# A change to a kernel

A Trainium2 kernel in raw Bass. Each change is traced through the code before it is run; then its result is given, and at the end why.

## The inputs

From the reference program:

~~~python
D_MODEL = 1024
BATCH = 1
SEQ = 512
DEPTH = 2
N_HEADS = 16
HEAD_DIM = D_MODEL // N_HEADS
D_FF = -(-8 * D_MODEL // (3 * 256)) * 256
N_A_LAYERS = DEPTH // 2
N_B_LAYERS = DEPTH - N_A_LAYERS
BLOCK = 128
ROPE_THETA = 10000.0
NORM_EPS = 1e-6
DILATED_BRANCHES = ((128, 1), (512, 4), (2048, 16))
DEPTH_2 = 1
HG_HEADS = 4
HG_KDIM = 128
HG_VDIM = 128
HG_KWIDTH = HG_HEADS * HG_KDIM
HG_WIDTH = HG_HEADS * HG_VDIM
DA_HEADS = 4
DA_HEAD_DIM = 64
DA_WIDTH = DA_HEADS * 2 * DA_HEAD_DIM
MIX_WIDTH = HG_WIDTH + DA_WIDTH
IN_SIZES = (HG_KWIDTH, HG_KWIDTH, HG_WIDTH, HG_WIDTH, DA_WIDTH, DA_WIDTH, DA_WIDTH)
IN_WIDTH = sum(IN_SIZES)
D_FF_2 = -(-8 * D_MODEL // (3 * 256)) * 256
CHUNK = 64
Q_BLOCK = 128
EPS = 1e-6
N_MOD = 6
_drawn_inputs = setup_inputs
def setup_inputs(seed=0):
    out = dict(first_inputs(seed))
    for name, value in second_inputs(seed + 1).items():
        if name != "x":
            out[name + "_2"] = value
    return out
def setup_inputs(seed=0):
    import zlib
    import numpy as np
    out = dict(_drawn_inputs(seed))
    spreads = {}
    factors = {'norm_mix': 3.272,
     'norm_kv': 8.0,
     'norm_ffn': 2.922,
     'norm_final': 2.708,
     'b_ada_2': 4.443,
     'norm1_w_2': 7.539,
     'hgrn_gnorm_w_2': 8.0,
     'diff_lambda_k1_2': 4.634,
     'diff_lambda_q2_2': 64.0,
     'diff_lambda_k2_2': 64.0,
     'diff_subln_w_2': 64.0,
     'norm2_w_2': 8.0,
     'final_norm_w_2': 7.678}
    for name, (base, spread) in spreads.items():
        noise = np.random.default_rng([zlib.crc32(name.encode()), seed]).standard_normal(out[name].shape)
        drawn = base * np.exp(spread * noise) if base else spread * noise
        out[name] = __import__('jax').numpy.asarray(drawn.astype(out[name].dtype))
    for name, factor in factors.items():
        out[name] = (out[name] * factor).astype(out[name].dtype)
    return out
~~~

## The kernel

This version passes the check below. Parts that the changes do not touch are left out, as marked.

~~~python
from contextlib import ExitStack
import concourse.bass as bass
import numpy as np
from concourse import mybir
P = 128
S = 512
D = 1024
KT = D // P
NB = S // P
F = 2816
FT = F // P
PAIRS = 8
HG = 4
EPS = 1e-6
UNIT = KT * P
KIB = 1024
F32 = mybir.dt.float32
F32R = mybir.dt.float32r
BF16 = mybir.dt.bfloat16
U8 = mybir.dt.uint8
ALU = mybir.AluOpType
ACT = mybir.ActivationFunctionType
AX_X = mybir.AxisListType.X
EXP_LN = "natural_log_exp_and_others"
LEVELS = (64, 32, 16, 8, 4, 2, 1)
OFF = (0, 512, 1024, 896)
TRI = 1280
VEC = {}
# ... lines 29 to 35 left out
NVEC = _at
class Since:
    def __init__(self, sem, base):
        self.sem, self.base = sem, base
def wait(eng, signal, value):
    if isinstance(value, int) and value <= 0:
        return
    if isinstance(signal, Since):
        eng.wait_ge(signal.sem, value + signal.base)
    else:
        eng.wait_ge(signal, value)
class Units:
    def __init__(self, weights, count, body, ring, before, used, widths=None):
        self.weights, self.count, self.body, self.ring = weights, count, body, ring
        self.first, self.used = before, list(used)
        self.widths = widths or [KT] * body
        self.last = False
    def per(self, slot):
        return sum(1 for j in range(self.body) if j % self.ring == slot)
    def after(self):
        return (self.first + self.count * self.body,
                [n + self.count * self.per(s) for s, n in enumerate(self.used)])
    def number(self, t, j):
        return t * self.body + (self.first + j)
    def slot(self, j):
        return j % self.body % self.ring
    def landings(self, t, j):
        s = self.slot(j)
        return t * (16 * self.per(s)) + 16 * (self.used[s] + j // self.ring + 1)
def build(nc, a, out):
    ctx = ExitStack()
    with ctx:
        base = -(-nc.sbuf_base // 64) * 64
        top = [base]
        def place(name, shape, dtype, at=None):
            size = int(np.prod(shape[1:])) * {F32: 4, F32R: 4, BF16: 2, U8: 1}[dtype]
            size = -(-size // 32) * 32
            if at is None:
                at, top[0] = top[0], top[0] + size
            t = nc.alloc_sbuf_tensor_at(name, shape, dtype, offset=at)
            return t
        def sem(name):
            return ctx.enter_context(nc.semaphore(name))
# ... lines 79 to 107 left out
        def layout(at0):
            at = [at0]
            def put(name, shape, dtype):
                size = int(np.prod(shape[1:])) * {F32: 4, F32R: 4, BF16: 2, U8: 1}[dtype]
                where[name] = at[0]
                t = place(name, shape, dtype, at[0])
                at[0] += -(-size // 32) * 32
                assert at[0] <= nc.sbuf_usable_end, (name, at[0], nc.sbuf_usable_end)
                return t
            return put
# ... lines 118 to 142 left out
        yl = put("yl", [P, KT, S], F32R)
        sine = put("sine", [P, S], F32)
        qrot = put("qrot", [P, S], F32)
        krot = put("krot", [P, S], F32)
# ... lines 147 to 174 left out
        bias_now = put("bias_now", [P, S], F32)
        oraw = put("oraw", [P, S], F32)
        onew = put("onew", [P, S], F32)
        xin = layout(region)("xin", [P, NB, D], F32)
        ps = ctx.enter_context(nc.psum_tensor("ps", [P, 8, S], F32))
        tri_ps = [ps[:, 3 * i:3 * i + 3, :].rearrange("p b n -> p (b n)")[:, 0:TRI] for i in range(2)]
        landed = [sem(f"landed{i}") for i in range(4)]
        hi_done = sem("hi_done")
        lo_done = sem("lo_done")
        mm_done = sem("mm_done")
        phases = []
        before, used = 0, [0] * 4
        for name, count, body, ring in (("qkv", 8, 3, 3), ("o_a", 2, 4, 4), ("gu0", 11, 4, 4), ("down0", 4, 6, 3),
                                        ("qkvb", 8, 3, 3), ("o_b", 2, 4, 4), ("gu1", 11, 4, 4), ("down1", 4, 6, 3),
                                        ("recur", 4, 4, 4), ("diff", 4, 3, 3), ("mix", 2, 4, 4),
                                        ("gu2", 11, 4, 4), ("down2", 4, 6, 3)):
            widths = [8, 8, 6, 8, 8, 6] if name.startswith("down") else None
            u = Units(a[name], count, body, ring, before, used, widths)
            before, used = u.after()
            phases.append(u)
            u.name = name
        phases[-1].last = True
        U = {u.name: u for u in phases}
        def swap_halves(sp, s, t, i):
            sp.wait_ge(s.out, 3 * t + (i + 1))
            for part in range(4):
                there, here = 32 * part, 32 * (part ^ 1)
                sp.dma_start(crossed[i][there:there + 32, :], tmp[i][here:here + 32, :]).then_inc(s.swapped[i], 16)
        def load_units(sp, at1):
            for u in phases:
                def one(t, j):
                    wait(sp, lo_done, u.number(t, j) - 2)
                    k = u.widths[j]
                    if u.widths[-1] < KT:
                        m, c = j // 3, 8 * (j % 3)
                        src = u.weights[t * 2 + m, :, c * P:(c + k) * P]
                    else:
                        src = u.weights[t * u.body + j, :, :]
                    sp.dma_start(raw[:, u.slot(j), 0:k * P], src).then_inc(landed[u.slot(j)], 16)
                start = 0
                if u.name == "qkvb":
                    for t in range(u.count):
                        one(t, 0)
                        if t >= 2:
                            swap_halves(sp, at1, t - 2, 1)
                        one(t, 1)
                        one(t, 2)
                        if t >= 1:
                            swap_halves(sp, at1, t - 1, 0)
                    continue
                if u.first == 0 or u.name == "o_b":
                    for j in range(u.body):
                        if u.name == "o_b" and j == 1:
                            swap_halves(sp, at1, PAIRS - 2, 1)
                        if u.name == "o_b" and j == 3:
                            for i in range(2):
                                swap_halves(sp, at1, PAIRS - 1, i)
                            sp.wait_ge(at1.peaked, 2 * PAIRS)
                            sp.wait_ge(at1.cosined, 2 * PAIRS)
# ... lines 234 to 238 left out
        def ahead(u, t, j, end):
            if end and u.last and j + 2 >= u.body:
                return None
            return (t, j + 2) if j + 2 < u.body else (t + 1, j + 2 - u.body)
        def split_hi(act, u, pos):
            if pos is None:
                return
            t, j = pos
            s, n = u.slot(j), u.widths[j] * P
            act.wait_ge(landed[s], u.landings(t, j))
            wait(act, mm_done, u.number(t, j) - 2)
            act.activation(whi[:, s, 0:n], raw[:, s, 0:n], ACT.Copy).then_inc(hi_done, 1)
        def split_lo(eng, u, pos, in_turn=False):
            if pos is None:
                return
            t, j = pos
            s, n = u.slot(j), u.widths[j] * P
            eng.wait_ge(hi_done, u.number(t, j) + 1)
            if in_turn:
                eng.wait_ge(lo_done, u.number(t, j))
            eng.tensor_tensor(wlo[:, s, 0:n], raw[:, s, 0:n], whi[:, s, 0:n].bitcast(F32),
                              ALU.subtract).then_inc(lo_done, 1)
# ... lines 261 to 276 left out
        def hold(eng, signal, value):
            wait(eng, signal, value)
            if not isinstance(value, int):
                eng.sem_inc(held[eng], 1)
        def column(name, k, n=1):
            at = VEC[name][0]
            return vec[:, bass.ds(k + at, n)] if not isinstance(k, int) else vec[:, at + k:at + k + n]
# ... lines 284 to 294 left out
            def __init__(self, summed=True, scaled=True):
                (self.h_new,
                 self.x_hi,
                 self.x_lo,
                 self.squared,
                 self.added,
                 self.total,
                 self.root,
                 self.rstd,
                 ) = (Since(s, n) for s, n in zip(Residual.sems, Residual.counts))
                more = (KT * summed, KT * scaled, KT * scaled, KT, KT + 1, 1, 2, 4)
                Residual.counts = [n + m for n, m in zip(Residual.counts, more)]
# ... lines 307 to 310 left out
        def residual_hi(act, r, m, gain):
            if not isinstance(m, int) or m >= 2:
                wait(act, r.added, m)
            hold(act, r.h_new, m + 1)
            if gain is None:
                return
            act.activation(xh[:, m], h[:, m], ACT.Copy, scale=column(gain, m)).then_inc(r.x_hi.sem, 1)
        def residual_sq(act, r, m, par):
            act.activation(sq[par][:, :], h[:, m], ACT.Square).then_inc(r.squared.sem, 1)
        def residual_lo(dve, r, m, gain):
            if gain is None:
                return
            wait(dve, r.x_hi, m + 1)
            dve.scalar_tensor_tensor(xl[:, m], h[:, m], column(gain, m), xh[:, m].bitcast(F32),
                                     ALU.mult, ALU.subtract).then_inc(r.x_lo.sem, 1)
        def pool_squares(pool, r, prior, ada=None):
            def load_ada(start, stop):
                for n in range(24 * ada + start, 24 * ada + min(stop, 24)):
                    wait(pool, ada_sum, n - 1)
                    pool.dma_start(ada_w[n % 2], a["ada"][n, :, :]).then_inc(ada_in[n % 2], 16)
            if ada is not None:
                wait(pool, (f0, f1)[ada].lo, FT)
                load_ada(0, 2)
            if prior is not None:
                wait(pool, prior.total, 1)
            pool.memset(sqsum[:, :], 0.0).then_inc(r.added.sem, 1)
            for m in range(KT):
                if ada is not None:
                    load_ada(3 * m + 2, 3 * m + 5)
                wait(pool, r.squared, m + 1)
                wait(pool, r.added, m + 1)
                pool.tensor_tensor(sqsum[:, :], sqsum[:, :], sq[m % 2][:, :], ALU.add).then_inc(r.added.sem, 1)
        def total(pe, r, bank):
            wait(pe, r.added, KT + 1)
            pe.matmul(ps[:, bank], ones[:, :], sqsum[:, :], start=True, stop=True).then_inc(r.total.sem, 1)
        def root(act, r):
            wait(act, r.rstd, 1)
            act.activation(tmp[3][:, :], var[:, :], ACT.Ln).then_inc(r.root.sem, 1)
            wait(act, r.root, 1)
            act.activation(tmp[4][:, :], tmp[3][:, :], ACT.Exp, scale=-0.5).then_inc(r.root.sem, 1)
        def refine(dve, r, bank, dst=None):
            refine_var(dve, r, bank)
            refine_rest(dve, r, dst)
        def refine_var(dve, r, bank):
            wait(dve, r.total, 1)
            dve.tensor_scalar(var[:, :], ps[:, bank], 1.0 / D, EPS, ALU.mult, ALU.add).then_inc(r.rstd.sem, 1)
        def refine_rest(dve, r, dst=None):
            dst = rstd if dst is None else dst
            wait(dve, r.root, 2)
            wait(dve, r.rstd, 1)
            dve.tensor_tensor(var[:, :], var[:, :], tmp[4][:, :], ALU.mult).then_inc(r.rstd.sem, 1)
            wait(dve, r.rstd, 2)
            dve.scalar_tensor_tensor(var[:, :], var[:, :], -0.5, tmp[4][:, :], ALU.mult, ALU.mult)\
               .then_inc(r.rstd.sem, 1)
            wait(dve, r.rstd, 3)
            dve.scalar_tensor_tensor(dst[:, :], var[:, :], 1.5, tmp[4][:, :], ALU.add, ALU.mult)\
               .then_inc(r.rstd.sem, 1)
# ... lines 368 to 373 left out
        z_log = sem("z_log")
        stay_done = sem("stay_done")
        stay_cut = sem("stay_cut")
        stay_rest = sem("stay_rest")
        cum_done = sem("cum_done")
        w_done = sem("w_done")
        pv_done = sem("pv_done")
        o_hi = sem("o_hi")
        o_lo = sem("o_lo")
        class FeedForward:
            sems = [sem(f"ff_{n}") for n in ("gate", "up", "silu", "prod", "hi", "lo")]
            def __init__(self, before):
                (self.gate,
                 self.up,
                 self.silu,
                 self.prod,
                 self.hi, self.lo) = (Since(s, before * FT) for s in FeedForward.sems)
        f0, f1, f2 = FeedForward(0), FeedForward(1), FeedForward(2)
        class Softmax:
            def __init__(self, tag):
                self.loaded = sem(f"{tag}_loaded")
                self.out = sem(f"{tag}_out")
                self.turned = sem(f"{tag}_turned")
                self.tok = sem(f"{tag}_tok")
                self.swapped = [sem(f"{tag}_swapped{i}") for i in range(2)]
                self.sined = sem(f"{tag}_sined")
                self.cosined = sem(f"{tag}_cosined")
                self.roped = sem(f"{tag}_roped")
                self.scored = sem(f"{tag}_scored")
                self.masked = sem(f"{tag}_masked")
                self.peaked = sem(f"{tag}_peaked")
                self.exped = sem(f"{tag}_exped")
                self.shared = sem(f"{tag}_shared")
                self.scaled = sem(f"{tag}_scaled")
                self.mixed = sem(f"{tag}_mixed")
                self.flipped = sem(f"{tag}_flipped")
                self.flat = sem(f"{tag}_flat")
                self.pv = sem(f"{tag}_pv")
                self.hi = sem(f"{tag}_hi")
                self.lo = sem(f"{tag}_lo")
        at1, at2 = Softmax("at1"), Softmax("at2")
        class HeadNorm:
            sems = [sem(f"hn_{n}") for n in ("copied", "squared", "total", "steps", "root", "scaled", "hi", "lo")]
            def __init__(self, before):
                (self.copied,
                 self.squared,
                 self.total,
                 self.steps,
                 self.root,
                 self.scaled,
                 self.hi, self.lo) = (Since(s, before * n) for s, n in
                                      zip(HeadNorm.sems, (HG, HG, HG, 4 * HG, 2 * HG, HG, HG, HG)))
# ... lines 426 to 436 left out
        rc = {n: sem(f"rc_{n}") for n in (
            "loaded", "out_v", "out_a", "gate", "log", "scan", "turned", "tok", "copied_q", "copied_g", "clear",
            "diff", "abs", "exp", "klev", "qlev", "kch", "qch", "level", "pick", "cross", "crossed", "gained",
            "pv", "masks")}
        def leading(t):
            return isinstance(t, int) and t == 0
        def pipelined(eng, u, stage_a, stage_g, stage_b, count):
            stage_g(0)
            stage_a(0)
            stage_g(1)
            stage_b(0)
            with eng.Fori(1, count - 1) as i:
                stage_a(i)
                stage_g(i + 1)
                stage_b(i)
            stage_a(count - 1)
            stage_b(count - 1)
        def res_act(act, u, r, gain, rooted=True):
            per = 1 if u.body == 4 else 3
            def body(t, end=False):
                for j in range(u.body):
                    split_hi(act, u, ahead(u, t, j, end))
                    if j % per == per - 1:
                        m = t * (u.body // per) + (j // per)
                        residual_hi(act, r, m, gain)
                        residual_sq(act, r, m, (j // per) % 2)
# ... lines 463 to 520 left out
            def body(t):
                for j in range(4):
                    split_hi(act, u, ahead(u, t, j, False))
                    if j % 2:
                        i = j // 2
                        n = 2 * t + (i + 1)
                        wait(act, f.gate, n)
                        act.activation(tmp[i][:, :], tmp[i][:, :], ACT.Silu).then_inc(f.silu.sem, 1)
                        hold(act, f.prod, n)
                        act.activation(acth[:, 2 * t + i], tmp[2 + i][:, :], ACT.Copy).then_inc(f.hi.sem, 1)
# ... lines 531 to 557 left out
        def ffn_pe(pe, u, f, ready, behind_first=None):
            def body(t):
                for j in range(4):
                    wait(pe, f.up, 2 * t + (j // 2 - 1))
                    first = isinstance(t, int) and j == 0
                    product(pe, u, t, j, j, xh, xl, ready=ready if first else None)
                    if first and behind_first is not None:
                        total(pe, behind_first, 7)
            body(0)
            with pe.Fori(1, u.count) as t:
                body(t)
        def ada_product(dve, half, t, j):
            n, par = t * 6 + (24 * half + j), j % 2
            dve.wait_ge(ada_in[par], t * 48 + 16 * ((24 * half + j) // 2 + 1))
            w = ada_w[par]
            dve.tensor_tensor(w.rearrange("p (k c) -> p k c", k=KT), w.rearrange("p (k c) -> p k c", k=KT),
                              csil.unsqueeze(2).to_broadcast((P, KT, P)), ALU.mult).then_inc(ada_scaled, 1)
            dve.wait_ge(ada_scaled, n + 1)
            wait(dve, ada_done, n - 1)
            dve.reduce_sum(ada_part[par], w.rearrange("p (k c) -> p c k", k=KT), AX_X).then_inc(ada_sum, 1)
        def ada_tile(pe, half, t, j):
            pe.wait_ge(ada_sum, t * 6 + (24 * half + j + 1))
            pe.matmul(ps[:, 4, bass.ds(t * 6 + j, 1)], ada_part[j % 2], ones[:, 0:1], start=True, stop=True)\
              .then_inc(ada_done, 1)
        def ada_evac(dve, half):
            dve.wait_ge(ada_done, 24 * (half + 1))
            dve.tensor_tensor(mod[:, 24 * half:24 * half + 24], ps[:, 4, 0:24], column("b_ada", 24 * half, 24),
                              ALU.add).then_inc(ada_out, 1)
        def setup_act(act):
            act.activation(csil, column("c", 0, KT), ACT.Silu).then_inc(set_a, 1)
            act.preload_act_table_set(EXP_LN)
            act.wait_ge(set_v, 4)
            act.activation(work[:, 2:4], work[:, 0:2], ACT.Exp).then_inc(set_a, 1)
            act.wait_ge(set_v, 6)
            act.activation(work[:, 16:24], work[:, 8:16], ACT.Exp).then_inc(set_a, 1)
        def setup_dve(dve):
            n = [0]
            def step(ins):
                n[0] += 1
                ins.then_inc(set_v, 1)
                dve.wait_ge(set_v, n[0])
# ... lines 599 to 613 left out
        def own_squares_act(act, r, ready):
            for m in range(KT):
                act.wait_ge(ready, m + 1)
                wait(act, r.added, m)
                act.activation(sq[m % 2][:, :], h[:, m], ACT.Square).then_inc(r.squared.sem, 1)
        def modulate_dve(dve, key, scale, shift):
            for m in range(KT):
                if m >= 2:
                    dve.wait_ge(n_lo[key], m - 1)
                    dve.wait_ge(n_hi[key], m - 1)
                dve.scalar_tensor_tensor(tmp[m % 2][:, :], h[:, m], scale[:, m:m + 1], rstd[:, :],
                                         ALU.mult, ALU.mult).then_inc(n_scaled[key], 1)
                if m:
                    lower_dve(dve, key, shift, m - 1)
            lower_dve(dve, key, shift, KT - 1)
        def lower_dve(dve, key, shift, m):
            dve.wait_ge(n_hi[key], m + 1)
            dve.scalar_tensor_tensor(xl[:, m], tmp[m % 2][:, :], mod[:, shift + m:shift + m + 1],
                                     xh[:, m].bitcast(F32), ALU.add, ALU.subtract).then_inc(n_lo[key], 1)
        def modulate_act(act, key, shift):
            for m in range(KT):
                act.wait_ge(n_scaled[key], m + 1)
                act.activation(xh[:, m], tmp[m % 2][:, :], ACT.Identity,
                               bias=mod[:, shift + m:shift + m + 1]).then_inc(n_hi[key], 1)
        def soft_pe(pe, u, s, two, vt, q, k, vtk, pr, prt):
            def a_(t):
# ... lines 640 to 654 left out
                for b in range(NB):
                    mm = pe.transpose(ps[:, 7, b * P:(b + 1) * P], vt[:, b * P:(b + 1) * P], ident[:, :])
                mm.then_inc(s.turned, 1)
            def b_(t):
                last = isinstance(t, int) and t == u.count - 1
# ... lines 660 to 687 left out
        def soft_act(act, s, two, vtk, pr, between=None):
            def a_(t):
                for n, i in enumerate((1, 0) if two else (0, 1)):
                    if n == 1:
                        act.wait_ge(s.turned, t + 1)
                        wait(act, s.pv, t)
                        act.activation(vtk[:, :, :].rearrange("p a b -> p (a b)"), ps[:, 7], ACT.Copy)\
# ... lines 695 to 705 left out
        def flat_act(act, s, prt, t):
            for i in range(len(prt)):
                act.wait_ge(s.flipped, t * len(prt) + (i + 1))
                act.activation(prt[i][:, :], tri_ps[i], ACT.Copy).then_inc(s.flat, 1)
        def soft_dve(dve, s, two, table, pr):
            order = (1, 0) if two else (0, 1)
            def peaks(t, n):
                i = order[n]
                for b, there in ((0, 1), (1, 5), (3, None), (2, 7)):
                    w = (NB - b) * P
# ... lines 716 to 724 left out
            def shares(t):
                for n, i in enumerate(order):
                    dve.wait_ge(s.exped, 8 * t + (4 * n + 4))
                    if two and i:
                        dve.reciprocal(work[:, 0:4], mass[:, 4:8]).then_inc(s.shared, 1)
                        dve.wait_ge(s.shared, 3 * t + 1)
                        dve.tensor_scalar(share[:, 4:8], work[:, 0:4], neglam, None, ALU.mult).then_inc(s.shared, 1)
                    else:
                        dve.reciprocal(share[:, 4 * i:4 * i + 4], mass[:, 4 * i:4 * i + 4]).then_inc(s.shared, 1)
            return peaks, shares
        def mix_dve(dve, s, pr, t):
            dve.wait_ge(s.shared, 3 * t + 3)
            for b in range(NB):
                w = slice(OFF[b], OFF[b] + (NB - b) * P)
                dve.wait_ge(s.scaled, 4 * t + (b + 1))
                dve.scalar_tensor_tensor(pr[0][:, w], pr[0][:, w], share[:, b:b + 1], pr[1][:, w],
                                         ALU.mult, ALU.add).then_inc(s.mixed, 1)
        def soft_pool(pool, s, two, pr, t):
            for i in ((1,) if two else (0, 1)):
                hold(pool, s.shared, 3 * t + 2 if two else 2 * t + (i + 1))
                for b in range(NB):
                    w = slice(OFF[b], OFF[b] + (NB - b) * P)
                    pool.tensor_scalar(pr[i][:, w], pr[i][:, w], share[:, 4 * i + b:4 * i + b + 1], None, ALU.mult)\
                        .then_inc(s.scaled, 1)
        def head_dve_copy(dve, hn, pv, t):
            dve.wait_ge(pv, t + 1)
            wait(dve, hn.scaled, t)
            dve.tensor_copy(oraw_of[hn][:, :], ps[:, 7]).then_inc(hn.copied.sem, 1)
        def head_act_root(act, hn, t):
            wait(act, hn.copied, t + 1)
            act.activation(onew_of[hn][:, :], oraw_of[hn][:, :], ACT.Square).then_inc(hn.squared.sem, 1)
            wait(act, hn.steps, 4 * t + 1)
            act.activation(tmp[1][:, :], var[:, :], ACT.Ln).then_inc(hn.root.sem, 1)
            wait(act, hn.root, 2 * t + 1)
            act.activation(tmp[1][:, :], tmp[1][:, :], ACT.Exp, scale=-0.5).then_inc(hn.root.sem, 1)
        def head_act_hi(act, hn, t, out_tile):
            hold(act, hn.scaled, t + 1)
            act.activation(oh[:, out_tile], onew_of[hn][:, :], ACT.Copy).then_inc(hn.hi.sem, 1)
        def head_pe(pe, hn, t):
            wait(pe, hn.squared, t + 1)
            pe.matmul(ps[:, 6], ones[:, :], onew_of[hn][:, :], start=True, stop=True).then_inc(hn.total.sem, 1)
        def head_dve_var(dve, hn, t):
            wait(dve, hn.total, t + 1)
            dve.tensor_scalar(var[:, :], ps[:, 6], 1.0 / P, EPS, ALU.mult, ALU.add).then_inc(hn.steps.sem, 1)
        def head_dve_root(dve, hn, t):
            wait(dve, hn.root, 2 * t + 2)
            wait(dve, hn.steps, 4 * t + 1)
            dve.tensor_tensor(var[:, :], var[:, :], tmp[1][:, :], ALU.mult).then_inc(hn.steps.sem, 1)
            wait(dve, hn.steps, 4 * t + 2)
            dve.scalar_tensor_tensor(var[:, :], var[:, :], -0.5, tmp[1][:, :], ALU.mult, ALU.mult)\
               .then_inc(hn.steps.sem, 1)
            wait(dve, hn.steps, 4 * t + 3)
            dve.scalar_tensor_tensor(var[:, :], var[:, :], 1.5, tmp[1][:, :], ALU.add, ALU.mult)\
               .then_inc(hn.steps.sem, 1)
        def head_dve_scale(dve, hn, t, gain, gate=None):
            wait(dve, hn.steps, 4 * t + 4)
            if gate is None:
                dve.scalar_tensor_tensor(onew_of[hn][:, :], oraw_of[hn][:, :], gain, var[:, :], ALU.mult, ALU.mult)\
                   .then_inc(hn.scaled.sem, 1)
            else:
                dve.scalar_tensor_tensor(oraw_of[hn][:, :], oraw_of[hn][:, :], gain, var[:, :], ALU.mult, ALU.mult)\
                   .then_inc(rc["gained"], 1)
                dve.wait_ge(rc["gained"], t + 1)
                dve.tensor_tensor(onew_of[hn][:, :], oraw_of[hn][:, :], gate[:, :], ALU.mult).then_inc(hn.scaled.sem, 1)
        def head_dve_lo(dve, hn, t, out_tile):
            wait(dve, hn.hi, t + 1)
            dve.tensor_tensor(ol[:, out_tile], onew_of[hn][:, :], oh[:, out_tile].bitcast(F32), ALU.subtract)\
               .then_inc(hn.lo.sem, 1)
# ... lines 793 to 808 left out
        def woven(eng, stage_g, stage_ag, stage_b, count):
            stage_g(0)
            stage_ag(0, 1)
            stage_b(0)
            with eng.Fori(1, count - 1) as i:
                stage_ag(i, i + 1)
                stage_b(i)
            stage_ag(count - 1, None)
            stage_b(count - 1)
        block = ctx.enter_context(nc.Block())
        @block.sync
        def _(sp):
            sp.dma_start(vec[:, :], a["vectors"]).then_inc(const_in, 16)
            sp.dma_start(ident[:, :], a["ident"]).then_inc(const_in, 16)
            sp.dma_start(causal[:, :], a["causal"]).then_inc(stick_in, 16)
            sp.dma_start(tri[:, :], a["negtri"]).then_inc(stick_in, 16)
            for b in range(NB):
                sp.dma_start(xin[:, b, :], a["x"][0, b * P:(b + 1) * P, :]).then_inc(x_in, 16)
            load_units(sp, at1)
            for b in range(NB):
                sp.wait_ge(fin_c, 2 * (b + 1))
                sp.dma_start(out[0, b * P:(b + 1) * P, :], xin[:, b, :]).then_inc(out_in, 16)
            sp.wait_ge(out_in, 16 * NB)
        @block.gpsimd
        def _(pool):
            pool.memset(ones[:, :], 1.0).then_inc(filled, 1)
            pool_squares(pool, rin, None)
            pool_squares(pool, r0a, rin)
            pool_squares(pool, r0f, r0a, ada=0)
            pool.wait_ge(mm_done, U["qkvb"].first)
            for buffer, name in ((sine[:, :], "sine"), (cosine, "cosine"), (dilated, "dilated")):
                pool.dma_start(buffer, a[name]).then_inc(at1.loaded, 16)
            pool.wait_ge(at1.loaded, 48)
            with pool.Fori(0, PAIRS) as t:
                soft_pool(pool, at1, False, prob, t)
            pool_squares(pool, r1a, r0f)
            pool_squares(pool, r1f, r1a, ada=1)
            pool_squares(pool, rx, r1f)
            pool.wait_ge(mm_done, U["recur"].first)
            pool.dma_start(restart[:, :], a["restart"]).then_inc(rc["loaded"], 16)
            masks = amat[:, 0:2, :].rearrange("p a b -> p (a b)")
            pool.dma_start(masks, a["levmask"]).then_inc(rc["loaded"], 16)
            pool.wait_ge(rc["loaded"], 32)
            pool.tensor_copy(levmask[:, :, :].rearrange("p a b -> p (a b)"), masks).then_inc(rc["masks"], 1)
            pool.wait_ge(rc["masks"], 1)
            wait(pool, rx.total, 1)
            u = U["recur"]
            def recur_ag(t, following):
                if following is not None:
                    split_lo(pool, u, ahead(u, following, 0, False), in_turn=leading(t))
                hold(pool, rc["out_v"], 2 * t + 1)
                hold(pool, rc["level"], 8 * t)
                hold(pool, rc["qlev"], 7 * t)
                pool.tensor_copy(hq[:, :], hqin[:, :]).then_inc(rc["copied_q"], 1)
                hold(pool, rc["pv"], t)
# ... lines 864 to 887 left out
        def _(act):
# ... lines 889 to 917 left out
            def following_hi(t, j):
                if t is not None:
                    split_hi(act, u, ahead(u, t, j, False))
            def stage_g(t):
                for j in range(3):
                    split_hi(act, u, ahead(u, t, j, False))
            def stage_b(t):
                for i in range(2):
                    act.wait_ge(cum_done, 2 * t + (i + 1))
                    act.activation(wexp[i][:, :], tri_ps[i], ACT.Exp).then_inc(w_done, 1)
                hold(act, pv_done, t + 1)
                act.activation(oh[:, t], ps[:, 7], ACT.Copy).then_inc(o_hi, 1)
# ... lines 930 to 933 left out
            res_act(act, U["down0"], r0f, "mix1", rooted=False)
            act.wait_ge(mm_done, U["qkvb"].first)
            for m in range(KT):
                act.activation(yh[:, m], h[:, m], ACT.Copy, scale=column("kv", m)).then_inc(y_hi, 1)
                if m == 4:
                    root(act, r0f)
            u = U["qkvb"]
            def output_hi(s, t):
                flat_act(act, s, probt, t)
                hold(act, s.pv, t + 1)
                act.activation(oh[:, t], ps[:, 7], ACT.Copy).then_inc(s.hi, 1)
# ... lines 945 to 952 left out
            u = U["recur"]
            def recur_g(t, part=None):
                for j in range(4) if part is None else (part,):
                    if part != 0:
                        split_hi(act, u, ahead(u, t, j, False))
                    if j == 1:
# ... lines 959 to 966 left out
            def recur_ag(t, following):
                if following is not None:
                    split_hi(act, u, ahead(u, following, 0, False))
                if not leading(t):
                    head_act_root(act, hn1, t - 1)
                act.wait_ge(rc["turned"], t + 1)
                wait(act, rc["pv"], t)
                act.activation(vtok2[:, :, :].rearrange("p a b -> p (a b)"), ps[:, 7], ACT.Copy)\
# ... lines 975 to 980 left out
                act.activation(elev[0][:, :], decay[:, :], ACT.Exp).then_inc(rc["exp"], 1)
                if not leading(t):
                    head_act_hi(act, hn1, t - 1, t - 1)
                for n in range(8):
# ... lines 985 to 996 left out
            def diff_g(t):
                for j in range(3):
                    split_hi(act, u, ahead(u, t, j, False))
            def between(t):
                if not leading(t):
                    head_act_hi(act, hn2, t - 1, t + (HG - 1))
            diff_soft = soft_act(act, at2, True, vtok3, dprob, between)
            def diff_ag(t, following):
                if not leading(t):
                    head_act_root(act, hn2, t - 1)
                diff_soft(t)
                if following is not None:
                    diff_g(following)
# ... lines 1010 to 1018 left out
        def _(dve):
# ... lines 1020 to 1052 left out
            def stage_g(t):
                for j in range(3):
                    split_lo(dve, u, ahead(u, t, j, False))
                    evacuate(t, j)
            def evacuate(t, j):
                dve.wait_ge(mm_done, u.number(t, j) + 1)
                if j == 0:
                    wait(dve, v_turned, t)
                    dve.tensor_tensor(vT[:, :], ps[:, 6], rstd[:, :], ALU.mult).then_inc(qkv_out, 1)
                elif j == 1:
                    wait(dve, z_done, 2 * t)
                    dve.scalar_tensor_tensor(qT[:, :], ps[:, 7], 0.125, rstd[:, :], ALU.mult, ALU.mult)\
                       .then_inc(qkv_out, 1)
                else:
                    dve.tensor_tensor(kT[:, :], ps[:, 6], rstd[:, :], ALU.mult).then_inc(qkv_out, 1)
            def stage_b(t):
                dve.wait_ge(o_hi, t + 1)
                dve.tensor_tensor(ol[:, t], ps[:, 7], oh[:, t].bitcast(F32), ALU.subtract).then_inc(o_lo, 1)
            woven(dve, stage_g, stage_ag, stage_b, PAIRS)
            res_dve(dve, U["o_a"], r0a, "ffn0")
            wait(dve, r0a.rstd, 4)
            ffn_dve(dve, U["gu0"], f0)
            res_dve(dve, U["down0"], r0f, "mix1", ada=0, refined=False)
            dve.wait_ge(mm_done, U["qkvb"].first)
            for m in range(KT):
                dve.wait_ge(y_hi, m + 1)
                dve.scalar_tensor_tensor(yl[:, m], h[:, m], column("kv", m), yh[:, m].bitcast(F32),
                                         ALU.mult, ALU.subtract).then_inc(y_lo, 1)
                if m == 3:
                    refine_var(dve, r0f, 7)
                if m == 5:
                    refine_rest(dve, r0f)
            wait(dve, r0f.rstd, 4)
            ada_evac(dve, 0)
            u = U["qkvb"]
            def turn(t, i, dst):
                dve.wait_ge(at1.swapped[i], 64 * t + 64)
                dve.tensor_tensor(dst[:, :], crossed[i], sine[:, :], ALU.mult).then_inc(at1.sined, 1)
                dve.wait_ge(at1.sined, 2 * t + (i + 1))
                dve.wait_ge(at1.cosined, 2 * t + (i + 1))
                dve.tensor_tensor(dst[:, :], dst[:, :], tmp[3 + i][:, :], ALU.add).then_inc(at1.roped, 1)
            def rope_g(t):
                split_lo(dve, u, ahead(u, t, 0, False))
                dve.wait_ge(mm_done, u.number(t, 0) + 1)
                wait(dve, at1.roped, 2 * t)
                dve.scalar_tensor_tensor(tmp[0][:, :], ps[:, 6], 0.125, rstd[:, :], ALU.mult, ALU.mult)\
                   .then_inc(at1.out, 1)
                if leading(t):
                    dve.wait_ge(at1.loaded, 48)
                dve.wait_ge(at1.out, 3 * t + 1)
                dve.tensor_tensor(tmp[3][:, :], tmp[0][:, :], cosine, ALU.mult).then_inc(at1.cosined, 1)
                split_lo(dve, u, ahead(u, t, 1, False))
                dve.wait_ge(mm_done, u.number(t, 1) + 1)
                dve.tensor_tensor(tmp[1][:, :], ps[:, 7], rstd[:, :], ALU.mult).then_inc(at1.out, 1)
                dve.wait_ge(at1.out, 3 * t + 2)
                dve.tensor_tensor(tmp[4][:, :], tmp[1][:, :], cosine, ALU.mult).then_inc(at1.cosined, 1)
                turn(t, 0, qrot)
                split_lo(dve, u, ahead(u, t, 2, False))
                dve.wait_ge(mm_done, u.number(t, 2) + 1)
                wait(dve, at1.turned, t)
                dve.tensor_tensor(tmp[2][:, :], ps[:, 6], rstd[:, :], ALU.mult).then_inc(at1.out, 1)
                turn(t, 1, krot)
            peaks, shares = soft_dve(dve, at1, False, dilated, prob)
            def soft_a(t):
                peaks(t, 0)
                peaks(t, 1)
                shares(t)
            def rope_b(t):
                dve.wait_ge(at1.hi, t + 1)
                dve.tensor_tensor(ol[:, t], ps[:, 7], oh[:, t].bitcast(F32), ALU.subtract).then_inc(at1.lo, 1)
            pipelined(dve, u, soft_a, rope_g, rope_b, PAIRS)
# ... lines 1124 to 1142 left out
            u = U["recur"]
            def recur_g(t, part=None):
                for j in range(4) if part is None else (part,):
                    if part is None:
                        split_lo(dve, u, ahead(u, t, j, False))
                    if j == 0:
                        wait(dve, rc["copied_q"], t)
                        dve.wait_ge(mm_done, u.number(t, j) + 1)
                        dve.tensor_copy(hqin[:, :], ps[:, 6]).then_inc(rc["out_v"], 1)
                    if j == 2:
                        wait(dve, rc["turned"], t)
                        dve.wait_ge(mm_done, u.number(t, j) + 1)
                        dve.tensor_copy(hvin[:, :], ps[:, 6]).then_inc(rc["out_v"], 1)
            def recur_ag(t, following):
# ... lines 1157 to 1159 left out
                dve.reciprocal(hfin[:, :], hfin[:, :]).then_inc(rc["gate"], 1)
                if not leading(t):
                    head_dve_var(dve, hn1, t - 1)
                dve.wait_ge(rc["gate"], 4 * t + 2)
# ... lines 1164 to 1166 left out
                dve.tensor_scalar(hk[:, :], hfin[:, :], -1.0, 1.0, ALU.mult, ALU.add).then_inc(rc["gate"], 1)
                if not leading(t):
                    head_dve_root(dve, hn1, t - 1)
                if isinstance(t, int) and t == 0:
# ... lines 1171 to 1177 left out
                def difference(n):
                    half = P if n == 0 else LEVELS[n - 1]
                    w = P if n == 0 else 2 * half
                    x = decay[:, :].rearrange("p (a w) -> p a w", w=w)
                    ref = x[:, :, half - 1:half].broadcast_to([P, S // w, w])
                    y = elev[(n + 1) % 2][:, :].rearrange("p (a w) -> p a w", w=w)
                    if n == 1:
# ... lines 1185 to 1195 left out
                difference(0)
                if not leading(t):
                    head_dve_scale(dve, hn1, t - 1, column("gnorm", 0), gate=hgate)
                if following is not None:
# ... lines 1200 to 1210 left out
                difference(1)
                if not leading(t):
                    head_dve_lo(dve, hn1, t - 1, t - 1)
                for n in range(len(LEVELS)):
# ... lines 1215 to 1241 left out
            def diff_out(t, j):
                dve.wait_ge(mm_done, u.number(t, j) + 1)
                if j == 0:
                    wait(dve, at2.turned, t)
                    dve.tensor_copy(vd[:, :], ps[:, 6]).then_inc(at2.out, 1)
                elif j == 1:
                    wait(dve, at2.scored, 8 * t)
                    dve.tensor_scalar(qd[:, :], ps[:, 7], 0.125, None, ALU.mult).then_inc(at2.out, 1)
                else:
                    dve.tensor_copy(kd[:, :], ps[:, 6]).then_inc(at2.out, 1)
            def diff_g(t):
                for j in range(3):
                    split_lo(dve, u, ahead(u, t, j, False), in_turn=leading(t) and j == 0)
                    diff_out(t, j)
            diff_peaks, diff_shares = soft_dve(dve, at2, True, bias_now, dprob)
            def diff_ag(t, following):
                if leading(t):
                    dve.wait_ge(at2.loaded, 16)
                wait(dve, at2.masked, 8 * t)
                dve.tensor_copy(bias_now[:, :], alibi[:, t]).then_inc(at2.roped, 1)
                if not leading(t):
                    head_dve_var(dve, hn2, t - 1)
                dve.wait_ge(at2.roped, t + 1)
                diff_peaks(t, 0)
                if not leading(t):
                    head_dve_root(dve, hn2, t - 1)
                    head_dve_scale(dve, hn2, t - 1, subln8)
# ... lines 1269 to 1294 left out
            for b in range(NB):
                for half in range(2):
                    dve.wait_ge(fin_t, 2 * b + half + 1)
                    dve.tensor_copy(xin[:, b, half * S:(half + 1) * S], ps[:, half]).then_inc(fin_c, 1)
        @block.tensor
        def _(pe):
# ... lines 1301 to 1344 left out
            def stage_b(t):
                for i in range(2):
                    pe.wait_ge(stay_rest, 2 * t + (i + 1))
                    for b in range(NB):
                        n = S - b * P
                        for part in (stay_hi[i], stay_lo[i]):
                            mm = pe.matmul(tri_ps[i][:, OFF[b]:OFF[b] + n], negtri[:, :],
                                           part[:, OFF[b]:OFF[b] + n], start=False, stop=False,
                                           skip_group_check=True)
                            for c in range(b + 1, NB):
                                d = (c - b) * P
                                mm = pe.matmul(tri_ps[i][:, OFF[b] + d:OFF[b] + n], negones[:, :],
                                               part[:, OFF[c]:OFF[c] + S - c * P], start=False, stop=False,
                                               skip_group_check=True)
                    mm.then_inc(cum_done, 1)
# ... lines 1360 to 1373 left out
            res_pe(pe, U["down0"], r0f, acth, actl, f0.lo, ada=0, sum_now=False)
            u = U["qkvb"]
            def rope_g(t):
                wait(pe, at1.out, 3 * t)
                if leading(t):
                    product(pe, u, t, 0, 6, xh, xl, ready=r0f.x_lo, midway=lambda: total(pe, r0f, 7))
                    wait(pe, r0f.rstd, 1)
                else:
                    product(pe, u, t, 0, 6, xh, xl)
                wait(pe, at1.tok, t)
                product(pe, u, t, 1, 7, yh, yl, ready=y_lo if leading(t) else None)
                pe.wait_ge(at1.out, 3 * t + 1)
                product(pe, u, t, 2, 6, yh, yl)
# ... lines 1387 to 1410 left out
            def recur_a(t):
                pe.wait_ge(rc["out_v"], 2 * t + 2)
                pe.wait_ge(rc["out_a"], 2 * t + 2)
                wait(pe, hn1.copied, t)
                for b in range(NB):
                    mm = pe.transpose(ps[:, 7, b * P:(b + 1) * P], hvin[:, b * P:(b + 1) * P], ident[:, :])
                mm.then_inc(rc["turned"], 1)
            def recur_b(t):
                for n in range(len(LEVELS) + 1):
# ... lines 1420 to 1449 left out
            def recur_c(t):
                if isinstance(t, int) and t == HG - 1:
                    pass
                else:
                    pe.wait_ge(rc["out_v"], 2 * t + 4)
                head_pe(pe, hn1, t)
# ... lines 1456 to 1472 left out
            def diff_c(t):
                if not (isinstance(t, int) and t == HG - 1):
                    pe.wait_ge(at2.out, 3 * t + 6)
                head_pe(pe, hn2, t)
            soft_a2, soft_b2 = soft_pe(pe, u, at2, True, vd, qd, kd, vtok3, dprob, [dprobt])
            normed(pe, u, soft_a2, diff_g, soft_b2, diff_c, HG)
            def mixed(k):
                wait(pe, *((hn1.lo, k + 1) if k < HG else (hn2.lo, k - HG + 1)))
# ... lines 1481 to 1484 left out
            for b in range(NB):
                for half in range(2):
                    pe.wait_ge(n_scaled["f"], 4 * half + 4)
                    if b:
                        pe.wait_ge(fin_c, 2 * b + half - 1)
                    for k in range(4):
                        mm = pe.transpose(ps[:, half, k * P:(k + 1) * P], h[:, half * 4 + k, b * P:(b + 1) * P],
                                          ident[:, :])
                    mm.then_inc(fin_t, 1)
def tiles(w):
    k, n = w.shape
    return w.reshape(k // P, P, n // P, P).transpose(2, 1, 0, 3).reshape(n // P, P, k)
def interleave(*parts):
    return np.stack(parts, 1).reshape(-1, *parts[0].shape[1:])
def features(v):
    return np.asarray(v).reshape(-1, P).T
def vectors(i):
    g = {"mix0": i["norm_mix"][0], "mix1": i["norm_mix"][1], "kv": i["norm_kv"], "ffn0": i["norm_ffn"][0],
         "ffn1": i["norm_ffn"][1], "final1": i["norm_final"], "norm1": i["norm1_w_2"], "norm2": i["norm2_w_2"],
         "final2": i["final_norm_w_2"], "c": i["c_2"][0], "b_ada": i["b_ada_2"][0],
         "lb0": i["hgrn_lb_logits_2"][0], "lb1": i["hgrn_lb_logits_2"][1], "gnorm": i["hgrn_gnorm_w_2"],
         "subln": i["diff_subln_w_2"]}
    cols = [features(np.asarray(v)) for v in g.values()]
    for n in ("q1", "k1", "q2", "k2"):
        cols.append(np.broadcast_to(np.asarray(i[f"diff_lambda_{n}_2"]), (P, 64)))
    return np.ascontiguousarray(np.concatenate(cols, 1))
def constants():
    p, c = np.arange(P)[:, None], np.arange(P)[None, :]
    half = 32
    frequency = np.float32(10000.0) ** (-np.arange(0, 2 * half, 2, dtype=np.float32) / np.float32(2 * half))
    angle = frequency[:, None] * np.arange(S, dtype=np.float32)[None, :]
    back = (S - P + p) - np.arange(S)[None, :]
    times = np.where(back >= 0, (back <= P).astype(int) + (back % 4 == 0) + (back % 16 == 0), 0)
    return {
        "ident": np.eye(P, dtype=np.float32),
        "causal": np.where(p < c, 0.0, -1e30).astype(np.float32),
        "negtri": np.where(p >= c, -1.0, 0.0).astype(np.float32),
        "cosine": np.tile(np.cos(angle), (4, 1)),
        "sine": np.tile(np.concatenate([-np.sin(angle), np.sin(angle)]), (2, 1)),
        "dilated": np.where(times > 0, np.log(np.maximum(times, 1)), -1e30).astype(np.float32),
        "alibi": np.stack([np.where(back >= 0, -(2.0 ** (-8.0 * (n + 1) / HG)) * back, -1e30)
                           for n in range(HG)], 1).astype(np.float32),
        "restart": np.broadcast_to((np.arange(S) % P > 0).astype(np.float32), (P, S)),
        "levmask": np.stack([(p // (2 * n) == c // (2 * n)) & (p % (2 * n) < n) & (c % (2 * n) >= n)
                             for n in LEVELS] + [p == c], 1).astype(np.float32).reshape(P, -1),
    }
def kernel(**inputs):
    import concourse.bacc as _bacc
    from concourse import mybir as _mybir
    from concourse.bass_utils import run_bass_kernel_spmd as _run
    i = {k: np.asarray(v) for k, v in inputs.items()}
    qkv, kv, w_in, W = i["w_qkv_a"][0], i["w_kv"], i["w_in_2"][0], HG * P
    arrays = {
        "x": i["x"],
        "vectors": vectors(i),
        "qkv": interleave(tiles(qkv[:, 2 * D:]), tiles(qkv[:, :D]), tiles(qkv[:, D:2 * D])),
        "o_a": tiles(i["w_o_a"][0]),
        "gu0": interleave(tiles(i["w_gate"][0]), tiles(i["w_up"][0])),
        "down0": tiles(i["w_down"][0]),
        "qkvb": interleave(tiles(i["w_q_b"][0]), tiles(kv[:, :D]), tiles(kv[:, D:])),
        "o_b": tiles(i["w_o_b"][0]),
        "gu1": interleave(tiles(i["w_gate"][1]), tiles(i["w_up"][1])),
        "down1": tiles(i["w_down"][1]),
        "ada": tiles(i["w_ada_2"][0]),
        "recur": interleave(*(tiles(w_in[:, n * W:(n + 1) * W]) for n in range(4))),
        "diff": interleave(*(tiles(w_in[:, n * W:(n + 1) * W]) for n in (6, 4, 5))),
        "mix": tiles(i["w_out_2"][0]),
        "gu2": interleave(tiles(i["w_ffn_gate_2"][0]), tiles(i["w_ffn_up_2"][0])),
        "down2": tiles(i["w_ffn_down_2"][0]),
        **constants(),
    }
    nc = _bacc.Bacc("TRN2", target_bir_lowering=False, num_devices=1)
    aps = {}
    for name, v in arrays.items():
        arrays[name] = v = np.ascontiguousarray(v)
        aps[name] = nc.dram_tensor(f"in_{name}", v.shape, _mybir.dt.from_np(v.dtype), kind="ExternalInput").ap()
    out = nc.dram_tensor("out_0", (1, S, D), F32, kind="ExternalOutput").ap()
    build(nc, aps, out)
    r = _run(nc, [{f"in_{n}": v for n, v in arrays.items()}], core_ids=[0])
    return r.results[0]["out_0"]
~~~

## The check

Each version is built for the chip and then run in the instruction-level simulator with its race detector on. The run must end, and the outputs must be finite and agree with the reference within bounds. A version can fail by a data race, a semaphore race, a deadlock, NaN or inf, wrong values, a read of memory that it has not written, or a refusal by the build. The simulator fills memory that was never written with NaN and refuses most reads of bytes that still belong to an earlier tile.

## Change 1, to the kernel above

~~~diff
--- before.py
+++ after.py
@@ -193,6 +193,7 @@
             before, used = u.after()
             phases.append(u)
             u.name = name
+            u.order = (1, 2, 0) if name == "qkvb" else None
         phases[-1].last = True
         U = {u.name: u for u in phases}
         def swap_halves(sp, s, t, i):
@@ -209,7 +210,7 @@
                         m, c = j // 3, 8 * (j % 3)
                         src = u.weights[t * 2 + m, :, c * P:(c + k) * P]
                     else:
-                        src = u.weights[t * u.body + j, :, :]
+                        src = u.weights[t * u.body + (u.order[j] if u.order else j), :, :]
                     sp.dma_start(raw[:, u.slot(j), 0:k * P], src).then_inc(landed[u.slot(j)], 16)
                 start = 0
                 if u.name == "qkvb":
@@ -392,6 +393,7 @@
         class Softmax:
             def __init__(self, tag):
                 self.loaded = sem(f"{tag}_loaded")
+                self.signed = sem(f"{tag}_signed")
                 self.out = sem(f"{tag}_out")
                 self.turned = sem(f"{tag}_turned")
                 self.tok = sem(f"{tag}_tok")
@@ -839,6 +841,9 @@
             for buffer, name in ((sine[:, :], "sine"), (cosine, "cosine"), (dilated, "dilated")):
                 pool.dma_start(buffer, a[name]).then_inc(at1.loaded, 16)
             pool.wait_ge(at1.loaded, 48)
+            for part in (0, 64):
+                turned = pool.tensor_scalar(sine[part:part + 32, :], sine[part:part + 32, :], -1.0, None, ALU.mult)
+            turned.then_inc(at1.signed, 1)
             with pool.Fori(0, PAIRS) as t:
                 soft_pool(pool, at1, False, prob, t)
             pool_squares(pool, r1a, r0f)
@@ -1099,6 +1104,7 @@
                    .then_inc(at1.out, 1)
                 if leading(t):
                     dve.wait_ge(at1.loaded, 48)
+                    dve.wait_ge(at1.signed, 1)
                 dve.wait_ge(at1.out, 3 * t + 1)
                 dve.tensor_tensor(tmp[3][:, :], tmp[0][:, :], cosine, ALU.mult).then_inc(at1.cosined, 1)
                 split_lo(dve, u, ahead(u, t, 1, False))
@@ -1513,14 +1519,18 @@
     half = 32
     frequency = np.float32(10000.0) ** (-np.arange(0, 2 * half, 2, dtype=np.float32) / np.float32(2 * half))
     angle = frequency[:, None] * np.arange(S, dtype=np.float32)[None, :]
+    swap = np.zeros((P, P), np.float32)
+    for m in range(P):
+        swap[m + half if m % (2 * half) < half else m - half, m] = -1.0 if m % (2 * half) < half else 1.0
     back = (S - P + p) - np.arange(S)[None, :]
     times = np.where(back >= 0, (back <= P).astype(int) + (back % 4 == 0) + (back % 16 == 0), 0)
     return {
         "ident": np.eye(P, dtype=np.float32),
         "causal": np.where(p < c, 0.0, -1e30).astype(np.float32),
         "negtri": np.where(p >= c, -1.0, 0.0).astype(np.float32),
+        "rot": swap,
         "cosine": np.tile(np.cos(angle), (4, 1)),
-        "sine": np.tile(np.concatenate([-np.sin(angle), np.sin(angle)]), (2, 1)),
+        "sine": np.tile(np.sin(angle), (4, 1)),
         "dilated": np.where(times > 0, np.log(np.maximum(times, 1)), -1e30).astype(np.float32),
         "alibi": np.stack([np.where(back >= 0, -(2.0 ** (-8.0 * (n + 1) / HG)) * back, -1e30)
                            for n in range(HG)], 1).astype(np.float32),
@@ -1541,7 +1551,7 @@
         "o_a": tiles(i["w_o_a"][0]),
         "gu0": interleave(tiles(i["w_gate"][0]), tiles(i["w_up"][0])),
         "down0": tiles(i["w_down"][0]),
-        "qkvb": interleave(tiles(i["w_q_b"][0]), tiles(kv[:, :D]), tiles(kv[:, D:])),
+        "qkvb": interleave(tiles(kv[:, D:]), tiles(i["w_q_b"][0]), tiles(kv[:, :D])),
         "o_b": tiles(i["w_o_b"][0]),
         "gu1": interleave(tiles(i["w_gate"][1]), tiles(i["w_up"][1])),
         "down1": tiles(i["w_down"][1]),
~~~

### Trace

1. The hunks in order.
- a. `u.order = (1, 2, 0)` for "qkvb", `None` for the other phases; a Python attribute.
- b. `one(t, j)` reads weight tile `t * u.body + u.order[j]`; destination `raw[:, u.slot(j)]` and `landed[...]` are unchanged.
- c. A new semaphore `signed` in `Softmax`, so two more in all (at1, at2).
- d. On GpSimd, after `pool.wait_ge(at1.loaded, 48)`: two in-place `tensor_scalar` multiplies by -1.0 on `sine[0:32]` and `sine[64:96]`; only the second increments `at1.signed`.
- e. On VectorE, `dve.wait_ge(at1.signed, 1)` in the leading trip of `rope_g`.
- f. Host: new constant "rot" [128, 128]; "sine" becomes `np.tile(np.sin(angle), (4, 1))`.
- g. Host: "qkvb" is interleaved as (v, q, k) in place of (q, k, v).

2. Hunks a, b, g: does each position j still get the same weights? `interleave` stacks on axis 1, so tile `3t + 0` is `kv[:, D:]` (v), `3t + 1` is `w_q_b` (q), `3t + 2` is `kv[:, :D]` (k). With order (1, 2, 0):
- t = 0: j = 0, 1, 2 read tiles 1, 2, 0, that is q0, k0, v0.
- t = 4: tiles 13, 14, 12, that is q4, k4, v4.
- t = 7: tiles 22, 23, 21; the array has 24 tiles, so all are in bounds.
The old sequence was q, k, v. PE's `rope_g` uses j = 0 with `xh, xl` into bank 6 (scaled by 0.125, q), j = 1 with `yh, yl` into bank 7 (k), j = 2 into bank 6 (v). The permutation cancels exactly.

3. Is `u.order[j]` indexed with a Python int? The "qkvb" branch runs `for t in range(u.count)` and calls `one(t, 0)`, `one(t, 1)`, `one(t, 2)` with literals, then `continue`. "qkvb" has `widths = [KT] * body`, so `u.widths[-1] < KT` is false and the changed branch is taken. For other phases `u.order` is `None` and the expression reduces to `j`. The tail of `load_units` is left out; the printed loop skips it for this phase.

4. Hunk f, values: `angle` is [32, 512]. The old table was `concatenate([-sin, sin])` tiled twice: rows 0-31 negative, 32-63 positive, 64-95 negative, 96-127 positive. The new table is sin in all four blocks, shape [128, 512], same dtype. The device loop takes `part` = 0 and 64 and negates rows 0-31 and 64-95, which restores the old table bit for bit. The code sits before `pool.Fori(0, PAIRS)`, so each block is negated once, not per trip.

5. "rot": the loop writes `swap[m + 32, m]` for m % 64 < 32 (largest: m = 95, row 127) and `swap[m - 32, m]` otherwise (smallest: m = 32, row 0), all in range. `kernel` declares `in_rot` as a DRAM input and passes the array in the same dictionary. No printed line reads `a["rot"]`, and it takes no SBUF.

6. Hunk c: can two more semaphores exhaust the supply? The Trainium skill's "Trainium Kernel Development and Optimization" gives 256 per NeuronCore. Printed ones: 7 for the weight ring, 8 `Residual` counters, 9 from `z_log` to `o_lo`, 6 feed-forward, 2 × 21 softmax before the change, 8 head-norm, 25 `rc`: 105. Further ones are in lines left out, and some of the 256 on the core are reserved; with 107 printed, two more likely still fit. `at2.signed` is never touched.

7. Hunk d, legality: both operands are SBUF float32, an immediate scalar, 32 partitions starting at 0 and 64, both quadrant starts. GpSimd is barred from PSUM only, and `sine` comes from `put`. The call form matches the printed `pool.tensor_scalar(pr[i][:, w], pr[i][:, w], ..., None, ALU.mult)`. Input and output are the same slice exactly.

8. Hunk d, what precedes: the bytes are written by `pool.dma_start(buffer, a[name]).then_inc(at1.loaded, 16)`, three DMAs, total 48. `pool.wait_ge(at1.loaded, 48)` asks for the full total, so all three have landed before the first multiply reads `sine`. Earlier users of the region were ordered before that DMA by `pool.wait_ge(mm_done, U["qkvb"].first)`, and the new writes follow the DMA's completion. The two multiplies touch disjoint partitions, 0-31 and 64-95, so neither reads what the other writes. The next GpSimd work, `soft_pool`, touches `prob` and `share`, not `sine`.

9. Hunks d and e: does one increment cover both multiplies? After the loop `turned` is the `part = 64` instruction. The reader is `turn`: `dve.tensor_tensor(dst[:, :], crossed[i], sine[:, :], ALU.mult)`, all 128 partitions. `pipelined` calls `stage_g(0)` first with an int, so `leading(0)` holds and `dve.wait_ge(at1.signed, 1)` comes before `turn(0, 0, qrot)` on VectorE. Rows 64-95 are plainly ordered. Rows 0-31 belong to the instruction without an increment. The Trainium skill's "GPSIMD Engine Reference" states that every core receives every instruction, idle cores still send a dummy request, a core begins instruction N+1 only when its share of N is finished, and an instruction completes when reads and writes are done on all eight cores. Cores 0-1 write rows 0-31 in the first multiply and take part in the second only afterwards, so the second's completion needs them past the first. The page's warning concerns a next GpSimd instruction reading another core's partitions without a semaphore wait, which step 8 excluded. The increment on the second multiply therefore stands behind the first one's writes.

10. Semaphore counts: `at1.signed` has one increment and one wait for 1, both outside any `Fori`. `rope_g(1)` has `leading` false, as do the loop trips i + 1 = 2 to 7. No other increment can meet the wait. Later reads of `sine` come after that wait in VectorE's stream, and nothing rewrites it in the printed lines.

11. Deadlock: the multiply depends on `mm_done >= U["qkvb"].first` and `at1.loaded >= 48`. VectorE already waited on `at1.loaded` 48 at the same point, which needed GpSimd to reach the DMAs just above. The new instructions have no wait of their own, and `soft_pool`'s `hold(pool, s.shared, ...)` comes after them. The shared VectorE/GpSimd port blocks for one instruction's length only. No cycle is formed.

12. Weighing: the weight permutation cancels, the sine table ends identical, and counts and space hold. The riskiest new access is the VectorE read of `sine[0:32]`, written by the multiply that carries no increment; it is closed by `turned.then_inc(at1.signed, 1)` on the following GpSimd instruction together with `dve.wait_ge(at1.signed, 1)`, on the completion rule in step 9. A race report there is the one remaining possibility, and less likely than not. The forecast is a pass.

Verdict before the run: it passes the check (chance of passing: 77 in 100).

### Result

The version failed with a data race.

~~~text
RaceCondition: Serialization hazard (Pool instruction with Q7 core 4 reading SBUF partitions 64-79 then Pool instruction with Q7 core 0 reading SBUF partitions 64-79): the earlier instruction is Pool instruction #57 and engine Pool is only synchronized with Pool instructions through #55 when the current instruction issues; two Q7 cores both reading, or both writing, the same 16 SBUF partitions at the same time can corrupt data and hang the Pool engine (seen on trn2 hardware). Make the Pool engine wait for the earlier instruction's completion before it issues the current one.
Earlier instruction:
I-973 :  PL TensorTensor wait:S[r_added]>=26 out=[dt.float32@sqsum_59_set:[[512, 128], [1, 512]]] in=[dt.float32@sqsum_59_set:[[512, 128], [1, 512]], dt.float32@tmps_64_set+2048:[[2560, 128], [1, 512]]] op=AluOpType.add  update:S[r_added]++1
Current instruction:
I-980 :  PL TensorScalarPtr out=[dt.float32@sine_89_set+32768:[[512, 32], [1, 512]]] in=[dt.float32@sine_89_set+32768:[[512, 32], [1, 512]], -1] op0=AluOpType.mult reverse0=False op1=AluOpType.bypass reverse1=False apply_transpose=False is_tensor_scalar_addr=False is_scalar_tensor_tensor=False is_tensor_tensor_scan=False negate_second_output=False  update:S[at1_signed]++1
~~~

## Trying a fix

The message sets I-973, Pool #57, against I-980. I-973 waits for `r_added` 26, base 18 plus `m + 1` = 8, so it is the last add of `pool_squares(pool, r0f, r0a, ada=0)`, on 128 partitions: core 4 serves 64-79. I-980 is the multiply of `sine[64:96]`. Cores are counted from the operand's start, so core 0 reads 64-79. GpSimd is synchronized only through #55: `mm_done` and `at1.loaded` say nothing of that add. The value 64 in `for part in (0, 64):` set it off. A repair must make GpSimd wait for the add's own increment, the ninth, before the multiplies. The full-width `soft_pool` that follows is already ordered through VectorE: `at1.signed`, then `s.shared`. No other printed GpSimd compute starts off partition 0.

~~~diff
--- before.py
+++ after.py
@@ -842,4 +842,5 @@
                 pool.dma_start(buffer, a[name]).then_inc(at1.loaded, 16)
             pool.wait_ge(at1.loaded, 48)
+            wait(pool, r0f.added, KT + 1)
             for part in (0, 64):
                 turned = pool.tensor_scalar(sine[part:part + 32, :], sine[part:part + 32, :], -1.0, None, ALU.mult)
~~~

The wait asks for 18 + 9 = 27, which only the completed add I-973 supplies, so core 4 is finished before core 0 takes partitions 64-79. The next increments of that counter come from `r1a`, later in GpSimd's own stream, so neither deadlock nor a miscount should follow. The remaining risk is rows 0-31 of `sine`, covered by the second multiply's increment alone; in-order completion should carry it. A pass is likely. Chance of passing: 86 in 100.

The patched version passed the check.

The run confirms that a wait for the ninth increment ends the report, and that the single increment on the second multiply satisfies the check; the patched version was not run on a chip. The patch cures the fault: GpSimd now waits for the add's completion before the multiplies. It keeps the whole change. A wait is not the only possible repair, as "A repair must" has it: one multiply on all 128 partitions from partition 0, with a sign per partition as its scalar, would keep each core on its own partitions.

## Why change 1 failed

The rule comes from the message: two Q7 cores must not both read, or both write, the same 16 partitions unsynchronized, whatever the tensor. Before the change the printed GpSimd compute operands all spanned 128 partitions from partition 0, so the same core kept the same partitions from one instruction to the next.

The message reports possible corruption and a hang of the Pool engine, seen on trn2 hardware.

The trace in hindsight. Step 8 checked predecessors only by the bytes of `sine`, then looked forward: "The next GpSimd work, `soft_pool`". No step visited the previous GpSimd compute instruction, the final `sqsum` add, for whose completion GpSimd did not wait.

Step 7 accepted "The call form matches the printed" one, but that operand starts at partition 0 and spans 128; a slice starting at 64 was new. Step 9 limited the hazard to "reading another core's partitions", "which step 8 excluded"; two cores that both read, or both write, the same partitions unsynchronized suffice, even in different tensors. It also never asked which cores serve `sine[64:96]`: cores are counted from the operand's start partition, so cores 0 and 1 do the work of both multiplies.

Step 9's single increment was not the reported fault, and the patched version passed with it unchanged. Step 12 was therefore false in calling a race on `sine[0:32]` "the one remaining possibility": the report was between two GpSimd instructions. The deciding counts in steps 2, 4 and 5 hold.

To carry over. When a change adds a GpSimd compute instruction, count its cores from the operand's start partition. Where a GpSimd compute instruction before or after it, in any tensor, has a different core reading, or a different core writing, the same 16 partitions, check that GpSimd waits between the two for the earlier one's completion, directly or through another engine.
